# A change to a kernel

A Trainium2 kernel in Tile for eight cores. Each change is traced through the code before it is run; then its result is given, and at the end why.

## The inputs

From the reference program:

~~~python
D_MODEL = 1024
BATCH = 1
SEQ = 256
DEPTH = 2
SSM_WIDTH = D_MODEL // 2
SSM_GROUP = 16
SSM_GROUPS = SSM_WIDTH // SSM_GROUP
SSM_STATE = 64
DT_MIN = 1e-3
DT_MAX = 1e-1
N_Q_HEADS = 8
N_KV_HEADS = 2
HEAD_DIM = 64
GQA_GROUP = N_Q_HEADS // N_KV_HEADS
CMP_BLOCK = 32
CMP_STRIDE = 16
CMP_HIDDEN = 256
SEL_BLOCK = 64
N_SEL = 16
WINDOW = 512
Q_BLOCK = 128
ROPE_THETA = 10000.0
N_NSA_BRANCH = 3
D_FF = 2816
CONV_WIDTH = 3
RMS_EPS = 1e-6
NEG_INF = -1e30
FORCE_BONUS = 1e4
Q_WIDTH = N_Q_HEADS * HEAD_DIM
KV_WIDTH = N_KV_HEADS * HEAD_DIM
IN_SPLITS = (SSM_WIDTH, Q_WIDTH, KV_WIDTH, KV_WIDTH, KV_WIDTH, KV_WIDTH, KV_WIDTH, KV_WIDTH, N_Q_HEADS * N_NSA_BRANCH, D_MODEL, D_MODEL)
IN_WIDTH = sum(IN_SPLITS)
kernel_name = 'hybrid_s5_nsa_convffn'
~~~

The reference program's inputs, by name, type and shape, before any split over the cores:

~~~text
x: bfloat16 [1, 256, 1024]
norm_mix: bfloat16 [2, 1024]
w_in: bfloat16 [2, 1024, 3864]
ssm_a_re: bfloat16 [2, 32, 64]
ssm_a_im: bfloat16 [2, 32, 64]
ssm_log_dt: bfloat16 [2, 32]
ssm_b_re: bfloat16 [2, 32, 64, 16]
ssm_b_im: bfloat16 [2, 32, 64, 16]
ssm_c_re: bfloat16 [2, 32, 16, 64]
ssm_c_im: bfloat16 [2, 32, 16, 64]
ssm_d: bfloat16 [2, 512]
ssm_w_glu: bfloat16 [2, 512, 1024]
cmp_pe_k: bfloat16 [2, 32, 64]
cmp_w1_k: bfloat16 [2, 2048, 256]
cmp_b1_k: bfloat16 [2, 256]
cmp_w2_k: bfloat16 [2, 256, 64]
cmp_pe_v: bfloat16 [2, 32, 64]
cmp_w1_v: bfloat16 [2, 2048, 256]
cmp_b1_v: bfloat16 [2, 256]
cmp_w2_v: bfloat16 [2, 256, 64]
w_branch_ssm: bfloat16 [2, 512, 1024]
w_branch_nsa: bfloat16 [2, 512, 1024]
w_out: bfloat16 [2, 1024, 1024]
norm_ffn: bfloat16 [2, 1024]
w_ffn_in: bfloat16 [2, 1024, 5632]
ffn_conv_w: bfloat16 [2, 3, 2816]
ffn_conv_b: bfloat16 [2, 2816]
w_ffn_out: bfloat16 [2, 2816, 1024]
norm_final: bfloat16 [1024]
~~~

## The kernel

This version passes the check below. Parts that the changes do not touch are left out, as marked.

~~~python
import math
import numpy as np
import ml_dtypes
from concourse import mybir
import concourse.bass as bass
from concourse.kernels.custom_comms.mesh import tile_mesh_allgather_device, tile_mesh_alltoall_device
BF = mybir.dt.bfloat16
F32 = mybir.dt.float32
HF = mybir.dt.float16
ACT = mybir.ActivationFunctionType
ALU = mybir.AluOpType
AX = mybir.AxisListType
G8 = [list(range(8))]
NEG = -1e30
R8 = ("core_a", "core_b", "hbm")
R4 = ("core_b", "hbm")
MAGIC = 12582912.0
DEPTH = 1.6
DEPTH0 = 4.0
NWARM = 16
NWARM0 = 7
NWARM2 = 8
NWARM3 = 4
NWARM4 = 10
TWO_PI = 6.283185307179586
# ... lines 26 to 43 left out
def _consts():
    p = np.arange(128)
    ident = np.eye(128)
    R = np.zeros((128, 128))
# ... lines 48 to 67 left out
    cosT = np.tile(np.cos(ang).T, (4, 1))
    sinT = np.tile(np.sin(ang).T, (4, 1))
# ... lines 70 to 86 left out
    tt = np.tile(np.arange(256, dtype=np.float32)[None, :], (128, 1))
# ... lines 88 to 94 left out
def kernel(tc, ins, outs):
    nc = tc.nc
    out = outs[0]
    L = 2
    ET = mybir.EngineType
    c0n, cbn, off, crn, ctn, gmn = _consts()
    NCB = cbn.shape[1]
# ... lines 102 to 114 left out
    with tc.sbuf_pool(name="wp", bufs=1) as wp, tc.sbuf_pool(name="sp", bufs=1) as sp, \
# ... lines 116 to 118 left out
        def ps(shape=(128, 512), dt=F32, name="ps"):
            return pp.tile(list(shape), dt, name=name, tag="ps")
# ... lines 121 to 123 left out
        def dma(o, i, cost=0.8):
            d = nc.sync.dma_start(out=o, in_=i)
            while gates:
                tc.add_manual_dep(d.ins, gates.pop().ins.name,
                                  mybir.DependencyInfo(mybir.DependencyClass.Sync, mybir.DependencyReason.DATA), reason="gate")
            ahead = 0.0
            for prev, c in reversed(dmas):
                if ahead >= depth[0] - 0.01:
                    tc.add_manual_dep(d.ins, prev.ins.name,
# ... lines 133 to 137 left out
        def dma_s(o, i):
            return nc.sync.dma_start(out=o, in_=i)
        xin = sp.tile([32, 1024], BF, name="xin")
        dma(xin[:], ins["x"][0, bass.ds(pid * 32, 32), :], 0.2)
        c0 = wp.tile([128, 256], BF, name="c0")
        dma(c0[:], c0_d[:, :], 0.2)
        IDN, ONES = c0[:, 0:128], c0[:, 128:256]
        W = [dict() for _ in range(L)]
        for l in range(L):
            w = W[l]
            w["in"] = wp.tile([128, 8, 520], BF, name=f"win{l}")
            w["w1"] = wp.tile([128, 8, 256], BF, name=f"w1{l}")
            w["w2"] = wp.tile([128, 2, 2, 64], BF, name=f"w2{l}")
            w["g"] = wp.tile([128, 8, 256], BF, name=f"wg{l}")
        def win(l, kind):
            wi = ins["w_in"][l].rearrange("(k p) c -> p k c", p=128)
            t = W[l]["in"]
            o, off_, n = {"q": (0, pid * 64 + 512, 64), "kc": (64, kvh * 64 + 1024, 64), "ks": (128, kvh * 64 + 1280, 64),
                          "kw": (192, kvh * 64 + 1536, 64), "u": (256, pid * 64, 64), "vc": (320, kvh * 64 + 1152, 64),
                          "vs": (384, kvh * 64 + 1408, 64), "vw": (448, kvh * 64 + 1664, 64), "gt": (512, pid * 3 + 1792, 3)}[kind]
            dma(t[:, :, o:o + n], wi[:, :, bass.ds(off_, n)], 0.73 if n > 3 else 0.45)
        def load_w1(l, between=()):
            for kv, nme in enumerate("kv"):
                s = ins["cmp_w1_" + nme][l].rearrange("(s d) c -> d s c", d=64)
                dma(W[l]["w1"][64 * kv:64 * kv + 64], s, 0.73)
                if between:
                    between[kv]()
        def load_w2(l, only=None):
            for kv, nme in enumerate("kv"):
                if only not in (None, kv):
                    continue
                dma_s(W[l]["w2"][:, kv], ins["cmp_w2_" + nme][l].rearrange("(s h) d -> h s d", h=128))
        def load_g(l, ks=(0, 4)):
            wi = ins["w_in"][l].rearrange("(k p) c -> p k c", p=128)
            for kk in ks:
                dma(W[l]["g"][:, kk:kk + 4, :], wi[:, kk:kk + 4, bass.ds(pid * 256 + 1816, 256)], 0.73)
        def load_big(l, names, between=None):
            for nme, src, kt in (("glu", "ssm_w_glu", 4), ("bn", "w_branch_nsa", 4), ("bs", "w_branch_ssm", 4), ("out", "w_out", 8)):
                if nme not in names:
                    continue
                W[l][nme] = wp.tile([128, kt, 1024], BF, name=f"w{nme}{l}", tag=f"w{nme}")
                s = ins[src][l].rearrange("(k p) c -> p k c", p=128)
                for k in range(kt):
                    dma(W[l][nme][:, k:k + 1, :], s[:, k:k + 1, :])
                    if between:
                        between.pop(0)()
        def load_fi(l, abs_):
            if abs_[0] == 0:
                W[l]["fi"] = wp.tile([128, 8, 2, 352], BF, name=f"wfi{l}", tag="wfi")
            s = ins["w_ffn_in"][l].rearrange("(k p) c -> p k c", p=128)
            for ab in abs_:
                for kk in range(0, 8, 4):
                    dma(W[l]["fi"][:, kk:kk + 4, ab, :], s[:, kk:kk + 4, bass.ds(pid * 352 + 2816 * ab, 352)], 1.09)
        def load_fo(l, fs):
            if fs[0] == 0:
                W[l]["fo"] = wp.tile([128, 3, 1024], BF, name=f"wfo{l}", tag="wfo")
            s = ins["w_ffn_out"][l]
            for f in fs:
                n = 128 if f < 2 else 96
                dma(W[l]["fo"][0:n, f, :], s[128 * f:128 * f + n])
        rowsA = sp.tile([16, 128], BF, name="rowsA")
        rowsS = sp.tile([8, 128], BF, name="rowsS")
        ldt = sp.tile([4, 2], BF, name="ldt")
        rowsL = sp.tile([4, 2, 64], BF, name="rowsL")
        pe_n = sp.tile([8, L, 128], BF, name="pe_n")
        Bn = sp.tile([128, 2, L, 2, 16], BF, name="Bn")
        Cn = sp.tile([64, 2, L, 64], BF, name="Cn")
        rowsB = sp.tile([8, 128], BF, name="rowsB")
        rowsD = sp.tile([2, 64], BF, name="rowsD")
# ... lines 207 to 213 left out
        ctt = wp.tile([128, 258], F32, name="ctt")
        dma(ctt[:], ct_d[:, :], 0.4)
        win(0, "kc")
        cr = wp.tile([128, 512], HF, name="cr")
        COS, SIN = cr[:, 0:256], cr[:, 256:512]
        cb = wp.tile([128, NCB], BF, name="cb")
        C = {k: cb[:, a:b] for k, (a, b) in off.items()}
        NC1 = off["cmk"][1]
        gmask = wp.tile([128, 8], F32, name="gmask")
        rows3 = sp.tile([48, 128], BF, name="rows3")
        nc.vector.memset(rows3[:], 0.0)
        def small3(i):
# ... lines 226 to 229 left out
            elif i < 5:
                f = i - 2
                n = 128 if f < 2 else 96
                dma_s(rows3[24 + 6 * f:30 + 6 * f, 0:n], ins["ffn_conv_w"].rearrange("l j c -> (l j) c")[:, 128 * f:128 * f + n])
            else:
                f = i - 5
                n = 128 if f < 2 else 96
                dma_s(rows3[42 + 2 * f:44 + 2 * f, 0:n], ins["ffn_conv_b"][:, 128 * f:128 * f + n])
        def gate(inst):
            gates.append(inst)
        def load_group0():
            def dma_b(ri):
                dma_s(Bn[:, ri], ins["ssm_b_" + ("re", "im")[ri]].rearrange("l (t g) p h -> (g p) l t h", t=2))
            def dma_c(ri):
                dma_s(Cn[:, ri], ins["ssm_c_" + ("re", "im")[ri]].rearrange("l g h p -> (g h) l p"))
# ... lines 245 to 268 left out
        dm = sp.tile([128, 1], F32, name="dm")
        nc.vector.memset(dm[:], 1.0)
        dmo = sp.tile([128, 1], F32, name="dmo")
        epst = sp.tile([128, 1], F32, name="epst")
        nc.vector.memset(epst[:], 1e-6)
        halfpi = sp.tile([128, 1], F32, name="halfpi")
        nc.vector.memset(halfpi[:], math.pi / 2)
        one1 = sp.tile([1, 1], F32, name="one1")
        nc.vector.memset(one1[:], 1.0)
        zero = sp.tile([128, 256], BF, name="zero")
        nc.gpsimd.memset(zero[:], 0.0)
        cs_s, pcz, vcz, apad = [], [], [], []
        for l in range(L):
            for lst, shp, nme in ((cs_s, [128, 4, 16], "csend"), (pcz, [128, 2, 128], "pc"), (vcz, [128, 64], "vc"), (apad, [128, 3, 258], "apad")):
                t = sp.tile(shp, HF, name=f"{nme}{l}")
                nc.gpsimd.memset(t[:], 0.0)
                lst.append(t)
        def table(func):
            act(out=dmo[:], in_=dm[:], func=func)
        wps = pw.tile([128, 512], F32, name="wps")
        def warm(n):
            for _ in range(n):
                mm(wps[:, 0:256], lhsT=IDN, rhs=c0[:], start=True, stop=True)
        table(ACT.Sqrt)
        id16 = wp.tile([128, 128], HF, name="id16")
        nc.vector.tensor_copy(out=id16[:], in_=IDN)
        xT = rp.tile([128, 8, 32], F32, name="xT", tag="xT")
# ... lines 296 to 299 left out
        colA = wp.tile([128, 16], F32, name="colA")
# ... lines 301 to 303 left out
        class Rms:
            def __init__(self, gcol, name, dt=HF, rows=False):
                self.rows = rows
                self.gcol, self.name, self.dt = gcol, name, dt
                self.sq = [rp.tile([128, 4, 32], BF, name="sq", tag=f"sq{j}") for j in range(2)]
                self.xg = [rp.tile([128, 4, 32], dt if rows else F32, name="xg", tag=f"xg{j}") for j in range(2)]
                self.s = ps((32, 1) if rows else (128, 32))
            def part(self, k0, x):
                n = x.shape[1]
                self.pre(k0, x)
                self.acc(k0, n)
            def pre(self, k0, x):
                n = x.shape[1]
                j, o = k0 // 4, k0 % 4
                act(out=self.sq[j][:, o:o + n], in_=x, func=ACT.Square)
                tt_(out=self.xg[j][:, o:o + n], in0=x, in1=self.gcol[:, k0:k0 + n].unsqueeze(2).to_broadcast([128, n, 32]), op=ALU.mult)
            def acc(self, k0, n):
                for k in range(k0, k0 + n):
                    if self.rows:
                        mm(self.s[:], lhsT=self.sq[k // 4][:, k % 4, :], rhs=ONES[:, 0:1], start=k == 0, stop=k == 7)
                        continue
                    mm(self.s[:], lhsT=ONES, rhs=self.sq[k // 4][:, k % 4, :], start=k == 0, stop=k == 7)
            def finish(self, nwarm):
                warm(nwarm)
                rs = rp.tile([128, 32], F32, name="rs", tag="rs")
                act(out=rs[:], in_=self.s[:], func=ACT.Sqrt, scale=1.0 / 1024, bias=epst[:])
                nc.vector.reciprocal(out=rs[:], in_=rs[:])
                h = [sp.tile([128, 4, 32], self.dt, name=f"{self.name}{j}") for j in range(2)]
                for j in range(2):
                    self.last = tt_(out=h[j][:], in0=self.xg[j][:], in1=rs[:].unsqueeze(1).to_broadcast([128, 4, 32]), op=ALU.mult)
                return h
        def allgather_h(h, name):
            ha = [rp.tile([128, 4, 8, 32], HF, name=f"{name}{j}", tag=f"hT{j}") for j in range(2)]
            with tc.collective(replica_groups=G8, shared_outs=[ha[0][:], ha[1][:]], sems=2) as cc:
                incs = [cc.remote_dma_broadcast_einops(ha[j][:], h[j][:], remote_sem=cc.sems[j], repeat="R p k t -> S p k R t") for j in range(2)]
                for j in range(2):
                    cc.wait_inc(cc.sems[j], incs[j], acquire=[ha[j][:]])
            return lambda k: ha[k // 4][:, k % 4]
        rm = Rms(colA[:, 0:8], "h_m0")
        warm(4)
        for j in range(2):
            rm.part(4 * j, xT[:, 4 * j:4 * j + 4])
        cols2 = wp.tile([128, 12], F32, name="cols2")
        den = sp.tile([128, 4], F32, name="den")
        dtm = sp.tile([128, 4], F32, name="dtm")
        hm = rm.finish(8)
        hT = allgather_h(hm, "hT_m0")
        gate(rm.last)
        load_group0()
        nc.vector.tensor_copy(out=rowsL[:], in_=ldt[:].unsqueeze(2).to_broadcast([4, 2, 64]))
        pt2 = ps((128, 12), BF)
        nc.tensor.transpose(pt2[:, 0:8], rowsS[:], IDN[0:8, 0:8])
        nc.tensor.transpose(pt2[:, 8:12], rowsL[:].rearrange("a g p -> a (g p)"), IDN[0:4, 0:4])
        warm(NWARM0)
        nc.vector.tensor_copy(out=cols2[:], in_=pt2[:])
        table(ACT.Exp)
        sm = {}
        def S4(nme):
            if nme not in sm:
                sm[nme] = sp.tile([128, 4], F32, name="s4" + nme)
            return sm[nme][:]
# ... lines 365 to 378 left out
        SC = 6.2831845
# ... lines 380 to 383 left out
        BT, CT, DD = [None] * L, [None] * L, [None] * L
        def prep_tables(l):
            prep_tables_a(l, *prep_tables_d(l))
        def prep_tables_d(l):
            tb = wp.tile([128, 2, 3, 256], HF, name=f"tab{l}")
            ph = r1.tile([128, 2, 256], F32, name="ph", tag=f"ph{l}")
            pr = r1.tile([128, 2, 256], F32, name="pr", tag=f"pr{l}")
            for T in range(2):
                th = sm["th"][:, 2 * l + T:2 * l + T + 1]
                ts_(out=pr[:, T, :], in0=ctt[:, 0:256], scalar1=th, scalar2=MAGIC, op0=ALU.mult, op1=ALU.add)
            ts_(out=pr[:], in0=pr[:], scalar1=MAGIC, scalar2=None, op0=ALU.subtract)
            for T in range(2):
                th = sm["th"][:, 2 * l + T:2 * l + T + 1]
                stt_(out=ph[:, T, :], in0=ctt[:, 0:256], scalar=th, in1=pr[:, T, :], op0=ALU.mult, op1=ALU.subtract)
            return tb, ph, pr
        def prep_tables_a(l, tb, ph, pr):
            act(out=pr[:], in_=ph[:], func=ACT.Abs)
            act(out=tb[:, :, 1, :], in_=ph[:], func=ACT.Sin, scale=SC)
            act(out=tb[:, :, 0, :], in_=pr[:], func=ACT.Sin, scale=-SC, bias=halfpi[:])
            if l == 0:
                act(out=tb[:, :, 2, :], in_=ph[:], func=ACT.Sin, scale=-SC)
            tabs.append((tb[:, :, 0, :], tb[:, :, 1, :], tb[:, :, 2, :]))
        def prep_B(l, eng=nc.gpsimd):
            bb = rp.tile([128, 2, 2, 16], F32, name="bb", tag="bb")
            tmp = rp.tile([128, 2, 2, 16], F32, name="btmp", tag="btmp")
            blk = rp.tile([128, 2, 2, 64], HF, name="blk", tag="blk")
            bt = wp.tile([64, 2, 2, 128], HF, name=f"BT{l}")
# ... lines 411 to 423 left out
        def prep_B1(l, bb, blk, eng):
            for ri in range(2):
                eng.tensor_tensor(out=blk[:, :, ri, :].rearrange("p t (g h) -> p t g h", h=16),
                    in0=bb[:, ri].unsqueeze(2).to_broadcast([128, 2, 4, 16]),
                    in1=C["bm"].rearrange("p (t g h) -> p t g h", t=2, h=16), op=ALU.mult)
        def prep_B2(l, blk, bt):
            pt = ps((64, 4, 128), HF)
            for j in range(4):
                nc.tensor.transpose(pt[:, j, :], blk[:, j // 2, j % 2, :], id16[:])
            nc.vector.tensor_copy(out=bt[:].rearrange("p a b c -> p (a b) c"), in_=pt[:])
            BT[l] = bt
        def prep_colsD():
            pt = ps((64, 2), BF)
            nc.tensor.transpose(pt[:], rowsD[:], IDN[0:2, 0:2])
            nc.vector.tensor_copy(out=colsD[:], in_=pt[:])
        def prep_C(l):
            cblk = rp.tile([64, 2, 2, 128], BF, name="cblk", tag="cblk")
            for ri in range(2):
                for T in range(2):
                    stt_(out=cblk[:, T, ri, :].rearrange("p (g s) -> p g s", g=2),
                         in0=Cn[:, ri, l, :].unsqueeze(1).to_broadcast([64, 2, 64]), scalar=1.0 if ri == 0 else -1.0,
                         in1=C["cmk"].rearrange("p (t g s) -> p t g s", t=2, g=2)[0:64, T], op0=ALU.mult, op1=ALU.mult)
            dd = wp.tile([64, 64], BF, name=f"dd{l}")
            ts_(out=dd[:], in0=IDN[0:64, 0:64], scalar1=colsD[:, l:l + 1], scalar2=None, op0=ALU.mult)
            DD[l] = dd
            return cblk
        def prep_C2(l, cblk):
            ct_ = wp.tile([128, 2, 2, 64], BF, name=f"CT{l}")
            pt = ps((128, 4, 64), BF)
            for j in range(4):
                nc.tensor.transpose(pt[:, j, :], cblk[:, j // 2, j % 2, :], IDN[0:64, 0:64])
            nc.vector.tensor_copy(out=ct_[:].rearrange("p a b c -> p (a b) c"), in_=pt[:])
            CT[l] = ct_
        cols3 = wp.tile([128, 48], F32, name="cols3")
        colsB = wp.tile([128, 2, L, 2], F32, name="colsB")
        colsD = wp.tile([64, 2], F32, name="colsD")
        gid = wp.tile([128, 2, 128], HF, name="gid")
        def prep_small():
            pt = ps((128, 26), BF)
            nc.tensor.transpose(pt[:, 0:8], rowsB[:], IDN[0:8, 0:8])
            for l in range(L):
                nc.tensor.transpose(pt[:, 8 + 8 * l:16 + 8 * l], pe_n[:, l, :], IDN[0:8, 0:8])
            for l in range(L):
                peT = wp.tile([128, 8], F32, name=f"peT{l}")
                nc.vector.tensor_copy(out=peT[:], in_=pt[:, 8 + 8 * l:16 + 8 * l])
                W[l]["peT"] = peT
            nc.vector.tensor_copy(out=colsB[:].rearrange("p v l h -> p (v l h)"), in_=pt[:, 0:8])
        def prep_cols3():
            pt = ps((128, 48), BF)
            nc.tensor.transpose(pt[:], rows3[:], IDN[0:48, 0:48])
            nc.vector.tensor_copy(out=cols3[:], in_=pt[:])
        tq0 = prep_tables_d(0)
        gt_ = nc.gpsimd.tensor_tensor
        def coeffs():
            gt_(out=S4("abr"), in0=S4("mag"), in1=S4("cs"), op=ALU.mult)
            gt_(out=S4("abi"), in0=S4("mag"), in1=S4("sn"), op=ALU.mult)
            nc.gpsimd.tensor_scalar(out=S4("abr"), in0=S4("abr"), scalar1=1.0, scalar2=None, op0=ALU.subtract)
            gt_(out=S4("t3"), in0=S4("abr"), in1=lr, op=ALU.mult)
            gt_(out=S4("t4"), in0=S4("abi"), in1=li, op=ALU.mult)
            gt_(out=S4("t5"), in0=S4("abi"), in1=lr, op=ALU.mult)
            gt_(out=S4("t6"), in0=S4("abr"), in1=li, op=ALU.mult)
            gt_(out=S4("t3"), in0=S4("t3"), in1=S4("t4"), op=ALU.add)
            gt_(out=S4("t5"), in0=S4("t5"), in1=S4("t6"), op=ALU.subtract)
            gt_(out=S4("fr"), in0=S4("t3"), in1=den[:], op=ALU.mult)
            gt_(out=S4("fi"), in0=S4("t5"), in1=den[:], op=ALU.mult)
        coeffs()
        bx0 = prep_B(0, nc.vector)
        def projs(groups, hT, wt, rows=None):
            p = [ps((128, 256)) for _ in groups]
            def half(g, j):
                lo, hi = groups[g]
                for k in range(4 * j, 4 * j + 4):
                    mm(p[g][0:hi - lo, :], lhsT=wt[:, k, lo:hi], rhs=hT(k), start=k == 0, stop=k == 7)
            for g in range(len(groups)):
                half(g, 0)
            for g in range(len(groups)):
                half(g, 1)
            return p
        def proj(lo, hi, hT, wt):
            return projs([(lo, hi)], hT, wt)[0]
        for l in range(L):
# ... lines 505 to 509 left out
            uT = rp.tile([64, 256], HF, name="uT", tag="uT")
            act(out=uT[:], in_=pC[0:64, :], func=ACT.Copy)
            kvs = r1.tile([128, 15, 8], F32, name="kvs", tag="kvs")
            kvc = r1.tile([128, 15, 8], HF, name="kvc", tag="kvc")
            def mine(t):
                return t.rearrange("p (m e) -> p m e", e=8)[:, bass.ds(r4, 29), :][:, 0:29:2, :]
            act(out=kvs[64:128], in_=mine(pC[64:128, :]), func=ACT.Copy)
            pcA = rp.tile([128, 256], HF, name="rpc", tag="rpc")
            psA = rp.tile([128, 256], HF, name="rps", tag="rps")
            tt_(out=pcA[:], in0=pA[:], in1=COS, op=ALU.mult)
            tt_(out=psA[:], in0=pA[:], in1=SIN, op=ALU.mult)
            bs = [r1.tile([128, 2, 256], HF, name=f"bs{T}", tag=f"bs{T}") for T in range(2)]
            m1 = [r1.tile([128, 2, 256], HF, name=f"m1{T}", tag=f"m1{T}") for T in range(2)]
            m2 = [r1.tile([128, 2, 256], HF, name=f"m2{T}", tag=f"m2{T}") for T in range(2)]
            pcB = rp.tile([128, 256], HF, name="rpc", tag="rpc")
            psB = rp.tile([128, 256], HF, name="rps", tag="rps")
            def bproj(between=None):
                b_ = [ps((128, 2, 256)) for _ in range(2)]
                for T in range(2):
                    for ri in range(2):
                        mm(b_[T][:, ri, :], lhsT=BT[l][:, T, ri, :], rhs=uT[:], start=True, stop=True)
                act(out=bs[0][:], in_=b_[0][:], func=ACT.Copy)
                if between:
                    between()
                act(out=bs[1][:], in_=b_[1][:], func=ACT.Copy)
            def modulate(T, eng):
                t2_ = eng.tensor_tensor
                if T == 1:
# ... lines 538 to 542 left out
                    for o in ops[1:]:
                        tc.add_manual_dep(o.ins, sent[0].ins.name,
# ... lines 545 to 550 left out
            def addpe():
                nc.gpsimd.tensor_tensor(out=kvc[:], in0=kvs[:], in1=w["peT"][:].unsqueeze(1).to_broadcast([128, 15, 8]), op=ALU.add)
            def keyrope():
                qc = ps((128, 256))
                mm(qc[0:64, :], lhsT=C["SIk"], rhs=pcA[:], start=True, stop=False)
                mm(qc[0:64, :], lhsT=C["SRk"], rhs=psA[:], start=False, stop=True)
                act(out=kvs[0:64], in_=mine(qc[0:64, :]), func=ACT.Copy)
                if l > 0:
                    addpe()
            hid = rp.tile([128, 4, 16], HF, name="hid", tag="hid")
            h1 = rp.tile([128, 4, 16], F32, name="h1", tag="h1")
            h2 = rp.tile([128, 4, 16], F32, name="h2", tag="h2")
            h3 = rp.tile([128, 4, 16], F32, name="h3", tag="h3")
            csend = cs_s[l]
            crecv = sp.tile([128, 8, 4, 16], HF, name=f"crecv{l}")
            wv = [r1.tile([128, 2, 256], HF, name=f"wv{T}", tag=f"wv{T}") for T in range(2)]
            Q = r1.tile([128, 256], HF, name="Q", tag="Q")
            K = r1.tile([128, 256], HF, name="K", tag="K")
            def scan(T, ri):
                nc.vector.tensor_tensor_scan(out=wv[T][:, ri, :], data0=sm["mag"][:, 2 * l + T:2 * l + T + 1].to_broadcast([128, 256]),
                                             data1=m1[T][:, ri, :], initial=0.0, op0=ALU.mult, op1=ALU.add)
            def vproj(i):
                for k in range(8):
                    mm(vp[:, i, 0:131], lhsT=hT(k)[:, 4 * i:4 * i + 4, :].rearrange("p s t -> p (s t)"), rhs=wt[:, k, 384:515], start=k == 0, stop=k == 7)
            negm = [rp.tile([128, 1], F32, name=f"negm{j}", tag=f"negm{j}") for j in range(4)]
            negc = rp.tile([128, 2], F32, name="negc", tag="negc")
            sums = [rp.tile([128, 2], F32, name=f"sums{j}", tag=f"sums{j}") for j in range(2)]
            sumc = rp.tile([128, 2], F32, name="sumc", tag="sumc")
            P = [r1.tile([128, 384], HF, name=f"P{j}", tag=f"P{j}") for j in range(2)]
            V = r1.tile([128, 2, 128], HF, name="V", tag="V")
            gt = rp.tile([128, 2, 3], F32, name="gt", tag="gt")
            wts = [rp.tile([128, 2], F32, name=f"wts{j}", tag=f"wts{j}") for j in range(3)]
            gtc = rp.tile([128, 2], F32, name="gtc", tag="gtc")
            dg = [r1.tile([128, 2, 128], HF, name=f"dg{j}", tag=f"dg{j}") for j in range(3)]
            PT = [r1.tile([128, 384], HF, name=f"PT{j}", tag=f"PT{j}") for j in range(2)]
            PTc = r1.tile([128, 256], HF, name="PTc", tag="PTc")
            e1 = [r1.tile([128, 2, 256], HF, name=f"e1{j}", tag=f"e1{j}") for j in range(2)]
            e2 = [r1.tile([128, 2, 256], HF, name=f"e2{j}", tag=f"e2{j}") for j in range(2)]
            rng = ((0, 128), (128, 384))
            sent = []
            def compress():
# ... lines 592 to 597 left out
                if l == 0:
                    nc.vector.tensor_copy(out=csend[:, 0:2, 0:15], in_=hk[:, :, 0:15])
                else:
                    act(out=csend[:, 0:2, 0:15], in_=hk[:, :, 0:15], func=ACT.Copy)
                sent.append(nc.vector.tensor_copy(out=csend[:, 2:4, 0:15], in_=hv[:, :, 0:15]))
                tile_mesh_allgather_device(tc, crecv[:].rearrange("p r a n -> p r (a n)"), csend[:].rearrange("p a n -> p (a n)"), "R p f -> S p R f", replica_groups=G8)
            def hsum():
                hs = ps((128, 4, 16))
                for r in range(8):
                    mm(hs[:].rearrange("p a n -> p (a n)"), lhsT=gid[:, r // 4, :], rhs=crecv[:, r].rearrange("p a n -> p (a n)"), start=r == 0, stop=r == 7)
                b1 = colsB[:, :, l, :].unsqueeze(3).to_broadcast([128, 2, 2, 16])
                tt_(out=h1[:].rearrange("p (v h) n -> p v h n", v=2), in0=hs[:].rearrange("p (v h) n -> p v h n", v=2), in1=b1, op=ALU.add)
                tt_(out=h2[:], in0=h1[:], in1=h1[:], op=ALU.mult)
                stt_(out=h2[:], in0=h2[:], scalar=1.0 / 0.044715, in1=h1[:], op0=ALU.add, op1=ALU.mult)
                act(out=h3[:], in_=h2[:], func=ACT.Tanh, scale=0.7978845608028654 * 0.044715)
            def hidden():
                stt_(out=hid[:], in0=h3[:], scalar=1.0, in1=h1[:], op0=ALU.add, op1=ALU.mult)
            def qproj():
                qq = ps((128, 256))
                mm(qq[:], lhsT=C["SIq"], rhs=pcA[:], start=True, stop=False)
                mm(qq[:], lhsT=C["SRq"], rhs=psA[:], start=False, stop=True)
                act(out=Q[:], in_=qq[:], func=ACT.Copy, scale=0.125)
            def kproj():
                kk = ps((128, 256))
                mm(kk[:], lhsT=IDN, rhs=pcB[:], start=True, stop=False)
                mm(kk[:], lhsT=C["R"], rhs=psB[:], start=False, stop=True)
                act(out=K[:], in_=kk[:], func=ACT.Copy)
            def ropeB(pB):
                tt_(out=pcB[:], in0=pB[:], in1=COS, op=ALU.mult)
                tt_(out=psB[:], in0=pB[:], in1=SIN, op=ALU.mult)
            S = []
            def scores_mm():
                for b in range(2):
                    hs = slice(64 * b, 64 * b + 64)
                    s_ = ps((128, 384))
                    mm(s_[:], lhsT=IDN, rhs=C["mfull"], start=True, stop=False)
                    mm(s_[:, 0:128], lhsT=Q[hs, 0:128], rhs=K[hs, 0:128], start=False, stop=False)
                    mm(s_[:, 128:384], lhsT=Q[hs, 128:256], rhs=K[hs, 0:256], start=False, stop=True)
                    S.append(s_)
            def rowmaxes():
                for b in range(2):
                    for i in range(2):
                        a0, a1 = rng[i]
                        nc.vector.tensor_reduce(out=negm[2 * b + i][:], in_=S[b][:, a0:a1], axis=AX.X, op=ALU.max, negate=True)
            def expS(b):
                for i in range(2):
                    a0, a1 = rng[i]
                    act(out=P[b][:, a0:a1], in_=S[b][:, a0:a1], func=ACT.Exp, bias=negm[2 * b + i][:], accum_out=sums[b][:, i:i + 1])
            if l == 0:
# ... lines 647 to 671 left out
                scan(0, 1)
            else:
                bproj(keyrope)
                pB = proj(128, 256, hT, wt)
# ... lines 676 to 699 left out
            gsend = sp.tile([128, 8, 2, 32], HF, name=f"gsend{l}")
            pgs = []
            def pghalf(j, h):
                if h == 0:
                    pgs.append(ps((128, 256)))
                for k in range(4 * h, 4 * h + 4):
                    mm(pgs[j][:], lhsT=w["g"][:, k, 128 * j:128 * j + 128], rhs=hT(k), start=k == 0, stop=k == 7)
            def gtanh(j):
                act(out=gsend[:, :, j, :], in_=pgs[j][:].rearrange("p (s t) -> p s t", t=32), func=ACT.Tanh, scale=0.5)
# ... lines 709 to 721 left out
            kc = rp.tile([64, 16], HF, name="kc", tag="kc")
# ... lines 723 to 731 left out
            def diag(b):
                for i in range(2):
                    ts_(out=dg[b][:, i, :], in0=IDN, scalar1=wts[b][:, i:i + 1], scalar2=None, op0=ALU.mult)
            def ptrans(b):
                p_ = ps((128, 384))
                mm(p_[:, 0:128], lhsT=P[b][:, 0:128], rhs=dg[b][:, 0, :], start=True, stop=True)
                mm(p_[:, 128:256], lhsT=P[b][:, 128:256], rhs=dg[b][:, 1, :], start=True, stop=True)
                mm(p_[:, 256:384], lhsT=P[b][:, 256:384], rhs=dg[b][:, 1, :], start=True, stop=True)
                return p_
            def demod(T, eng):
                t2_ = eng.tensor_tensor
                if T == 0:
                    for ri in range(2):
                        t2_(out=e1[T][:, ri], in0=wv[T][:, ri], in1=ct[:, T, :], op=ALU.mult)
                else:
                    t2_(out=e1[T][:], in0=wv[T][:], in1=ct[:, T, :].unsqueeze(1).to_broadcast([128, 2, 256]), op=ALU.mult)
                t2_(out=e2[T][:, 0, :], in0=wv[T][:, 1, :], in1=nt[:, T, :], op=ALU.mult)
                t2_(out=e2[T][:, 1, :], in0=wv[T][:, 0, :], in1=st[:, T, :], op=ALU.mult)
# ... lines 750 to 772 left out
            nc.vector.tensor_copy(out=PT[0][:], in_=pt0[:])
            op = [ps((128, 128)) for _ in range(2)]
            yp = ps((64, 256))
            mm(yp[:], lhsT=DD[l][:], rhs=uT[:], start=True, stop=False)
            for T in range(2):
                for e in (e1, e2):
                    for ri in range(2):
                        mm(yp[:], lhsT=CT[l][:, T, ri, :], rhs=e[T][:, ri, :], start=False, stop=(T == 1 and ri == 1 and e is e2))
            pcT = ps((128, 256))
            for i in range(2):
                mm(pcT[:, 128 * i:128 * i + 128], lhsT=Pc[:, i, :], rhs=dg[2][:, i, :], start=True, stop=True)
            nc.vector.tensor_copy(out=PTc[:], in_=pcT[:])
            for i in range(2):
                for b in range(2):
                    vv = V[:, :, 64 * b:64 * b + 64]
                    if i == 0:
                        mm(op[i][64:128, :], lhsT=vv[:, 0], rhs=PT[b][:, 0:128], start=b == 0, stop=False)
                    else:
                        mm(op[i][64:128, :], lhsT=vv[:, 0], rhs=PT[b][:, 128:256], start=b == 0, stop=False)
                        mm(op[i][64:128, :], lhsT=vv[:, 1], rhs=PT[b][:, 256:384], start=False, stop=False)
            for i in range(2):
                mm(op[i][64:128, :], lhsT=vc[:], rhs=PTc[:, 128 * i:128 * i + 128], start=False, stop=True)
            if l > 0:
                pghalf(1, 0)
                pghalf(1, 1)
            snd = sp.tile([128, 8, 32], HF, name=f"snd{l}")
            act(out=snd[0:64].rearrange("p s t -> p (s t)"), in_=yp[:], func=ACT.Gelu_apprx_tanh)
            last = nc.vector.tensor_copy(out=snd[64:128, 0:4].rearrange("p s t -> p (s t)"), in_=op[0][64:128, :])
            act(out=snd[64:128, 4:8].rearrange("p s t -> p (s t)"), in_=op[1][64:128, :], func=ACT.Copy)
            rcv = sp.tile([128, 8, 32], HF, name=f"rcv{l}")
            tile_mesh_alltoall_device(tc, rcv[:], snd[:], replica_groups=G8)
            if l > 0:
                gtanh(0)
                gtanh(1)
            grecv = sp.tile([128, 8, 2, 32], HF, name=f"grecv{l}")
            tile_mesh_alltoall_device(tc, grecv[:].rearrange("p s g t -> p s (g t)"), gsend[:].rearrange("p s g t -> p s (g t)"), replica_groups=G8, stream="g")
            gate(last)
            load_fi(l, (0,))
            warm(NWARM3)
            if l == 0:
                prep_cols3()
            yk = rp.tile([128, 4, 32], HF, name="yk", tag="yk")
            ok = rp.tile([128, 4, 32], HF, name="ok", tag="ok")
            for hh in range(2):
                nc.vector.tensor_copy(out=yk[64 * hh:64 * hh + 64], in_=rcv[0:64, hh::2, :])
            for hh in range(2):
                act(out=ok[64 * hh:64 * hh + 64], in_=rcv[64:128, hh::2, :], func=ACT.Copy)
            z = ps((128, 8, 32))
            for m in (4, 5, 6, 7, 0, 1, 2, 3):
                for k in range(4):
                    mm(z[:, m, :], lhsT=w["glu"][:, k, 128 * m:128 * m + 128], rhs=yk[:, k, :], start=k == 0, stop=k == 3)
            yn = ps((128, 8, 32))
            for m in range(8):
                for k in range(4):
                    mm(yn[:, m, :], lhsT=w["bn"][:, k, 128 * m:128 * m + 128], rhs=ok[:, k, :], start=k == 0, stop=k == 3)
            zt = rp.tile([128, 4, 32], F32, name="zt", tag="zt")
            act(out=zt[:], in_=z[:, 4:8, :], func=ACT.Tanh, scale=0.5)
            table(ACT.Sqrt)
            zz = rp.tile([128, 4, 32], HF, name="zz", tag="zz")
            stt_(out=zz[:], in0=zt[:], scalar=1.0, in1=z[:, 0:4, :], op0=ALU.add, op1=ALU.mult)
            t2 = rp.tile([128, 8, 32], F32, name="t2", tag="t2")
            stt_(out=t2[:], in0=grecv[:, 4:8].rearrange("p s g t -> p (s g) t"), scalar=1.0, in1=yn[:], op0=ALU.add, op1=ALU.mult)
            xo = [ps((128, 4, 32)), ps((128, 4, 32))]
            for j in range(2):
                mm(xo[j][:].rearrange("p m t -> p (m t)"), lhsT=IDN, rhs=zero[:, 0:128], start=True, stop=False)
            t1 = rp.tile([128, 8, 32], F32, name="t1", tag="t1")
            mg = [rp.tile([128, 2, 32], HF, name="mg", tag=f"mg{q}") for q in range(4)]
            ysq = []
            for q in range(4):
                ys = ps((128, 2, 32))
                for m in range(2):
                    for k in range(4):
                        mm(ys[:, m, :], lhsT=w["bs"][:, k, 256 * q + 128 * m:256 * q + 128 * m + 128], rhs=zz[:, k, :], start=k == 0, stop=k == 3)
                ysq.append(ys)
            def t1q(q):
                stt_(out=t1[:, 2 * q:2 * q + 2], in0=grecv[:, q].rearrange("p g t -> p g t"), scalar=1.0, in1=ysq[q][:], op0=ALU.add, op1=ALU.mult)
            t1q(0)
            for q in range(4):
                if q < 3:
                    t1q(q + 1)
                tt_(out=mg[q][:], in0=t1[:, 2 * q:2 * q + 2], in1=t2[:, 2 * q:2 * q + 2], op=ALU.add)
            xT2 = rp.tile([128, 8, 32], F32, name="xT", tag="xT")
            rm = Rms(cols3[:, 8 * l:8 * l + 8], f"h_f{l}")
            for q in range(4):
                for j in range(2):
                    for k in (2 * q, 2 * q + 1):
                        for m in range(4):
                            mm(xo[j][:, m, :], lhsT=w["out"][:, k, 512 * j + 128 * m:512 * j + 128 * m + 128], rhs=mg[q][:, k % 2, :], start=False, stop=(k == 7 and m == 3))
            for j in range(2):
                sl = slice(4 * j, 4 * j + 4)
                stt_(out=xT2[:, sl], in0=xo[j][:], scalar=0.25, in1=xT[:, sl], op0=ALU.mult, op1=ALU.add)
            for j in range(2):
                rm.part(4 * j, xT2[:, 4 * j:4 * j + 4])
            xT = xT2
            load_fo(l, (0, 1))
            hf = rm.finish(NWARM)
            hT = allgather_h(hf, f"hT_f{l}")
            gate(rm.last)
            depth[0] = 2.4
            load_fi(l, (1,))
            load_fo(l, (2,))
            if l == 0:
                load_w1(1)
                load_w2(1)
                depth[0] = DEPTH
                for kd in ("u", "vc", "q", "kc", "ks", "kw"):
                    win(1, kd)
            table(ACT.Gelu_apprx_tanh)
            if l == 0:
                ts_(out=tabs[1][2], in0=tabs[1][1], scalar1=-1.0, scalar2=None, op0=ALU.mult)
                bx = prep_B(1)
                cx = prep_C(1)
            table(ACT.Gelu_apprx_tanh)
            ap_ = apad[l]
            cd = rp.tile([128, 3, 128], BF, name="cd", tag="cd")
            wc = 36 + 3 * l
            tt_(out=cd[:], in0=IDN.unsqueeze(1).to_broadcast([128, 3, 128]), in1=cols3[:, wc:wc + 3].unsqueeze(2).to_broadcast([128, 3, 128]), op=ALU.mult)
            def ffps(items):
                p = [ps((128, 256)) for _ in items]
                for j in range(2):
                    for g, (ab, f) in enumerate(items):
                        n = 128 if f < 2 else 96
                        for k in range(4 * j, 4 * j + 4):
                            mm(p[g][0:n, :], lhsT=w["fi"][:, k, ab, 128 * f:128 * f + n], rhs=hT(k), start=k == 0, stop=k == 7)
                return p
            pas = ffps([(0, 0), (0, 1)]) + ffps([(0, 2)])
            cv, hd = [], []
            ga = [r1.tile([128, 256], HF, name="ga", tag=f"ga{f}") for f in range(3)]
            for f in range(3):
                n = 128 if f < 2 else 96
                act(out=ap_[0:n, f, 2:258], in_=pas[f][0:n, :], func=ACT.Copy)
                wc = 24 + 6 * f + 3 * l
                if f == 2:
                    break
                c = r1.tile([128, 256], F32, name="cv", tag=f"cv{f}")
                ts_(out=c[0:n], in0=ap_[0:n, f, 2:258], scalar1=cols3[0:n, wc + 2:wc + 3], scalar2=cols3[0:n, 42 + 2 * f + l:43 + 2 * f + l], op0=ALU.mult, op1=ALU.add)
                for j in (1, 0):
                    stt_(out=c[0:n], in0=ap_[0:n, f, j:j + 256], scalar=cols3[0:n, wc + j:wc + j + 1], in1=c[0:n], op0=ALU.mult, op1=ALU.add)
                cv.append(c)
            for f in range(3):
                n = 128 if f < 2 else 96
                pb = ffps([(1, f)])[0]
                if f == 0:
                    pcv = ps((128, 256))
                    for j in range(3):
                        mm(pcv[0:96, :], lhsT=cd[0:96, j, 0:96], rhs=ap_[0:96, 2, j:j + 256], start=j == 0, stop=j == 2)
                    act(out=ga[0][:], in_=cv[0][:], func=ACT.Gelu_apprx_tanh)
                    act(out=ga[2][0:96], in_=pcv[0:96, :], func=ACT.Gelu_apprx_tanh, bias=cols3[0:96, 46 + l:47 + l])
                    act(out=ga[1][:], in_=cv[1][:], func=ACT.Gelu_apprx_tanh)
                h_ = r1.tile([128, 256], HF, name="hd", tag=f"hd{f}")
                tt_(out=h_[0:n], in0=ga[f][0:n], in1=pb[0:n, :], op=ALU.mult)
                hd.append(h_)
            xT2 = rp.tile([128, 8, 32], F32, name="xT", tag="xT")
            fsnd = [sp.tile([128, 8, 2, 32], HF, name=f"fsnd{l}{j}", tag=f"fsnd{j}") for j in range(4)]
            frcv = [sp.tile([128, 8, 2, 32], HF, name=f"frcv{l}{j}", tag=f"frcv{j}") for j in range(4)]
            def fout(p, m, fs):
                for f in fs:
                    n = 128 if f < 2 else 96
                    mm(p[:], lhsT=w["fo"][0:n, f, 128 * m:128 * m + 128], rhs=hd[f][0:n, :], start=f == 0, stop=f == 2)
            with tc.collective(replica_groups=G8, shared_outs=[t[:] for t in frcv], sems=4) as cc:
                incs = []
                po = [ps((128, 256)) for _ in range(4)]
                for m in range(4):
                    fout(po[m], m, (0, 1))
                for j in range(4):
                    for m in (2 * j, 2 * j + 1):
                        if m >= 4:
                            po.append(ps((128, 256)))
                        fout(po[m], m, (2,) if m < 4 else (0, 1, 2))
                    act(out=fsnd[j][:, :, 0, :], in_=po[2 * j][:].rearrange("p (s t) -> p s t", t=32), func=ACT.Copy)
                    last = nc.vector.tensor_copy(out=fsnd[j][:, :, 1, :], in_=po[2 * j + 1][:].rearrange("p (s t) -> p s t", t=32))
                    incs.append(cc.remote_dma_broadcast_einops(frcv[j][:].rearrange("p s m t -> p s (m t)"), fsnd[j][:].rearrange("p s m t -> p s (m t)"),
                                                               remote_sem=cc.sems[j], rearrange="R P S F -> S P R F"))
                for j in range(4):
                    cc.wait_inc(cc.sems[j], incs[j], acquire=[frcv[j][:]])
            table(ACT.Sqrt)
            if l == 0:
                gate(last)
                load_g(1, (0,))
                win(1, "vs")
                win(1, "vw")
                load_g(1, (4,))
            if l + 1 < L:
                rm = Rms(colA[:, 8:16], f"h_m{l + 1}")
            else:
                rm = Rms(cols3[:, 16:24], "h_fin", BF, True)
            fxs = [ps((128, 2, 32)) for _ in range(4)]
            ptf = []
            def rows(q):
                pt = ps((32, 2, 128), BF)
                for k in range(2):
                    nc.tensor.transpose(pt[:, k, :], rm.xg[q // 2][:, 2 * (q % 2) + k, :], IDN)
                ptf.append(pt)
            for j in range(4):
                fx = fxs[j]
                for r in range(8):
                    mm(fx[:], lhsT=IDN, rhs=frcv[j][:, r], start=r == 0, stop=r == 7)
                sl = slice(2 * j, 2 * j + 2)
                if j in (1, 2):
                    warm(2)
                tt_(out=xT2[:, sl], in0=fx[:], in1=xT[:, sl], op=ALU.add)
                if j > 0:
                    rm.pre(2 * j - 2, xT2[:, 2 * j - 2:2 * j])
            rm.pre(6, xT2[:, 6:8])
            if l + 1 == L:
                for q in range(3):
                    rows(q)
            warm(2)
            rm.acc(0, 8)
            xT = xT2
            if l + 1 < L:
                hm = rm.finish(9)
                prep_B2(1, *bx)
                prep_C2(1, cx)
                warm(7)
                hT = allgather_h(hm, f"hT_m{l + 1}")
                gate(rm.last)
                win(1, "gt")
                depth[0] = 2.4
                load_big(1, ("glu", "bn", "bs"))
                depth[0] = DEPTH
                load_big(1, ("out",))
                table(ACT.Exp)
        rsf = rp.tile([32, 1], F32, name="rsf", tag="rsf")
        act(out=rsf[:], in_=rm.s[:], func=ACT.Sqrt, scale=1.0 / 1024, bias=epst[0:32])
        rows(3)
        nc.vector.reciprocal(out=rsf[:], in_=rsf[:])
        osb = [sp.tile([32, 256], BF, name=f"osb{q}") for q in range(4)]
        oall = [wp.tile([32, 8, 256], BF, name=f"oall{q}", tag=("wout", "wglu", "wbn", "wbs")[q]) for q in range(4)]
        with tc.collective(replica_groups=G8, shared_outs=[t[:] for t in oall], sems=4) as cc:
            incs = []
            for q in range(4):
                pv_ = ptf[q][:].rearrange("p k c -> p (k c)")
                if q % 2:
                    ts_(out=osb[q][:], in0=pv_, scalar1=rsf[:], scalar2=None, op0=ALU.mult)
                else:
                    act(out=osb[q][:], in_=pv_, func=ACT.Copy, scale=rsf[:])
                incs.append(cc.remote_dma_broadcast_einops(oall[q][:], osb[q][:], remote_sem=cc.sems[q], repeat="R p f -> S p R f"))
            for q in range(4):
                cc.wait_inc(cc.sems[q], incs[q], acquire=[oall[q][:]])
        for q in range(4):
            (nc.sync if q % 2 == 0 else nc.scalar).dma_start(out=out[0].rearrange("(r p) c -> p r c", p=32)[:, :, 256 * q:256 * q + 256], in_=oall[q][:])
~~~

## The check

Each version is built for the chip and then run in the instruction-level simulator with its race detector on. The run must end, and the outputs must be finite and agree with the reference within bounds. A version can fail by a data race, a semaphore race, a deadlock, NaN or inf, wrong values, a read of memory that it has not written, or a refusal by the build. The simulator fills memory that was never written with NaN and refuses most reads of bytes that still belong to an earlier tile. Tile gives a tile its slot at its first write; tiles of one tag take their slots in the order in which the code first writes them, while other ready work may be reordered; a deadlock over slots is found when the kernel is built. The race detector takes semaphore waits and drains, with what follows from them, as order. Queue order serves between TensorE's matmuls and transposes, except in the row-tile case below; on another engine it does not order a compute instruction's write after an earlier compute instruction's read, whatever the distance. It also counts as data races, when nothing orders them, two engines on one PSUM bank and 32-partition quadrant, reads included; two matmuls from different row tiles of one tiling mode into one bank and quadrant; and two Pool instructions in which different Q7 cores both read or both write the same 16 partitions, the cores being counted from each operand's start partition. A wait on an engine's compute instruction covers its earlier compute instructions. Most reads of SBUF or PSUM bytes last written under another tensor's name are refused, padding included.

## Change 1, to the kernel above

~~~diff
--- before.py
+++ after.py
@@ -970,15 +970,18 @@
                 sl = slice(2 * j, 2 * j + 2)
                 if j in (1, 2):
                     warm(2)
+                if j == 3:
+                    rm.acc(0, 6)
                 tt_(out=xT2[:, sl], in0=fx[:], in1=xT[:, sl], op=ALU.add)
                 if j > 0:
                     rm.pre(2 * j - 2, xT2[:, 2 * j - 2:2 * j])
             rm.pre(6, xT2[:, 6:8])
             if l + 1 == L:
-                for q in range(3):
-                    rows(q)
-            warm(2)
-            rm.acc(0, 8)
+                rows(0)
+                rows(1)
+            else:
+                warm(2)
+            rm.acc(6, 2)
             xT = xT2
             if l + 1 < L:
                 hm = rm.finish(9)
@@ -995,6 +998,7 @@
                 table(ACT.Exp)
         rsf = rp.tile([32, 1], F32, name="rsf", tag="rsf")
         act(out=rsf[:], in_=rm.s[:], func=ACT.Sqrt, scale=1.0 / 1024, bias=epst[0:32])
+        rows(2)
         rows(3)
         nc.vector.reciprocal(out=rsf[:], in_=rsf[:])
         osb = [sp.tile([32, 256], BF, name=f"osb{q}") for q in range(4)]
@@ -1003,7 +1007,7 @@
             incs = []
             for q in range(4):
                 pv_ = ptf[q][:].rearrange("p k c -> p (k c)")
-                if q % 2:
+                if q % 2 == 0:
                     ts_(out=osb[q][:], in0=pv_, scalar1=rsf[:], scalar2=None, op0=ALU.mult)
                 else:
                     act(out=osb[q][:], in_=pv_, func=ACT.Copy, scale=rsf[:])
~~~

### Trace

1. The hunks, in order.
(a) In the `for j in range(4)` loop over `fxs`, `if j == 3: rm.acc(0, 6)` is added before the `tt_` that writes `xT2[:, sl]`. It touches `rm.s` (PSUM, tag "ps") and reads `rm.sq[0]` and `rm.sq[1]` (tags "sq0", "sq1").
(b) After the loop, the last layer issues `rows(0)` and `rows(1)` rather than three; `warm(2)` moves to the other layer; `rm.acc(0, 8)` becomes `rm.acc(6, 2)`.
(c) `rows(2)` is issued after the `act` that writes `rsf`.
(d) The parity test is swapped: q = 0, 2 go through `ts_`, and q = 1, 3 through `act`, from `ptf[q]` into `osb[q]`.

2. Hunk (a), what the matmuls read. `acc` runs `for k in range(k0, k0 + n)` and takes `self.sq[k // 4][:, k % 4, :]`. `rm.acc(0, 6)` gives k = 0, 1, 2, 3 from `sq[0]` columns 0 to 3, then k = 4, 5 from `sq[1]` columns 0 and 1. Each of the six is an operand of a matmul: `lhsT` when `rows` is true (l = 1), `rhs` when it is not (l = 0).

3. Who writes those columns? Only `pre` does: `act(out=self.sq[j][:, o:o + n], in_=x, func=ACT.Square)` with `j, o = k0 // 4, k0 % 4`. In the fx loop the call is `if j > 0: rm.pre(2 * j - 2, xT2[:, 2 * j - 2:2 * j])`. By hand:
- j = 0: fx[0] matmuls, `tt_` writes xT2[0:2], no `pre`.
- j = 1: fx[1], `warm(2)`, `tt_` writes xT2[2:4], `pre(0)` writes sq[0] columns 0, 1.
- j = 2: fx[2], `warm(2)`, `tt_` writes xT2[4:6], `pre(2)` writes sq[0] columns 2, 3.
- j = 3: fx[3] matmuls, then `rm.acc(0, 6)`, then `tt_` writes xT2[6:8], then `pre(4)`, which writes sq[1] columns 0, 1.
- after the loop: `pre(6)` writes sq[1] columns 2, 3.

4. Does something earlier fill sq[1] for k = 4 and 5? At the point of `acc(0, 6)` the `pre` calls made are `pre(0)` and `pre(2)` only, which cover k = 0 to 3. The call for k = 4, 5 is `pre(4)`, in the same trip but below `acc`. `rm` is a fresh object, made just above by `Rms(colA[:, 8:16], ...)` or `Rms(cols3[:, 16:24], "h_fin", BF, True)`, and its `__init__` calls `rp.tile([128, 4, 32], BF, name="sq", tag=f"sq{j}")` anew without writing. So `sq[1]` of this object has no write at all in code order before these two matmuls.

5. Could the dependency tracking push the matmuls behind `pre(4)`? Dependencies follow from accesses in the order they are traced. The matmul for k = 4 is traced first and finds no writer of this tile; the later `act` Square is then a write after a read, and would have to follow the matmul instead. So no edge rescues the order. Also, the tile gets its slot at its first write, which comes after this read, so at the read the tile has no bytes of its own. Whatever slot tag "sq1" has is memory of the earlier `Rms` object's `sq[1]` (that of `h_f0` or `h_f1`, written by `rm.part(4, ...)`), or memory not written. A read of either kind is refused; this is met first at l = 0, in `rm` for `h_m1`, on every schedule.

6. Is the sum otherwise sound? `start=k == 0` is at `acc(0, 6)` and `stop=k == 7` at `acc(6, 2)`, so `rm.s` has one group, with `start` only on its first matmul. `warm` writes `wps`, a tile in a separate pool, and the `rows` transposes write `ptf` tiles. Two live tiles never share a bank, so the interruption does not clear the `has_written` bits of `rm.s`, which the Trainium skill's page "PSUM — Partial Sum Buffer" says are cleared per bank and quadrant. For k = 6, 7 the columns come from `pre(6)`, placed above `acc(6, 2)`. This part closes; only k = 4, 5 are wrong.

7. PSUM slots of tag "ps". The first writes near the end at l = 1 now run fx0, fx1, fx2, fx3, `rm.s`, ptf0, ptf1, ptf2, ptf3. That is nine tiles, and the pool's `bufs` is in lines left out. The fx tiles are released by their `tt_`, which wait on nothing later, and `rm.s` is released by the `act` into `rsf`, whose inputs are `acc` and `epst`. ptf2 and ptf3 can take slots of fx tiles. No cycle shows from the printed lines.

8. Hunks (b) and (c). `rows(0)` and `rows(1)` read `rm.xg[0]` columns 0 to 3, written by `pre(0)` and `pre(2)`. `rows(2)` reads `rm.xg[1]` columns 0, 1, written by `pre(4)`, and `rows(3)` columns 2, 3 from `pre(6)`; both stand later in the code than their writers. The appends to `ptf` still run 0, 1, 2, 3, so `ptf[q]` holds quarter q. Moving `warm(2)` to the other layer drops only throwaway matmuls and no wait.

9. Hunk (d). `ts_(... scalar1=rsf[:] ...)` takes a [32, 1] fp32 scalar, and `act(... scale=rsf[:])` a per-partition scale; both forms were in use already, with q exchanged. VectorE and ScalarE may read bf16 from PSUM at an element-aligned address, as that same page says. `osb[q]` is SBUF. Nothing fails here.

10. Weighing. One fault stands, and it is certain: at j = 3 `rm.acc(0, 6)` feeds TensorE `sq[1]` columns 0 and 1 before `rm.pre(4, ...)` gives that tile its first write. The forecast is that the version does not pass and stops on a read of a tile that has not been written, whose slot is either unfilled or still the earlier tile's. A less likely form is that the read without an allocated slot is caught at the build, as a refusal or a slot deadlock; wrong values would need the read to be let through.

Verdict before the run: it reads memory that it has not written, or goes out of bounds (chance of passing: 3 in 100).

### Result

The version read memory that it had not written, or went out of bounds.

~~~text
concourse.bass_interp.WorkerFailure: Worker process crashed during simulation: 1 (exit code 1), 2 (exit code 1), 3 (exit code 1), 4 (exit code 1), 5 (exit code 1), 7 (exit code 1), 8 (exit code 1)
Worker 1 raised RuntimeError: Attempt to read data for sbuf tensor sq_1196 (id: 198) accessed memory that's potentially conflicting with
- sq_201 (line 308, id: 48)
(The other workers' errors are in this exception's `raised`, and on stderr.)
~~~

## Trying a fix

Steps 3 to 5 already found this fault. `sq_1196` (id 198) is the fresh `sq[1]` that `rm.acc(0, 6)` reads before its first write; `sq_201` (id 48, made at line 308) is an earlier `Rms` tile still owning those bytes. The six-matmul `acc` must follow `rm.pre(4, ...)`.

~~~diff
--- before.py
+++ after.py
@@ -971,9 +971,9 @@
                 if j in (1, 2):
                     warm(2)
-                if j == 3:
-                    rm.acc(0, 6)
                 tt_(out=xT2[:, sl], in0=fx[:], in1=xT[:, sl], op=ALU.add)
                 if j > 0:
                     rm.pre(2 * j - 2, xT2[:, 2 * j - 2:2 * j])
+                if j == 3:
+                    rm.acc(0, 6)
             rm.pre(6, xT2[:, 6:8])
             if l + 1 == L:
~~~

At j = 3, `pre(4)` now writes `sq[1]` columns 0 and 1 before `acc(0, 6)` reads them, and `acc(6, 2)` still follows `pre(6)`. The group keeps one start and one stop. First writes of tag "ps" keep their order: four fx tiles, `rm.s`, four ptf tiles. The `bufs` count is not printed, but fx slots free before ptf2 and ptf3 need them. The swapped engines are the remaining small risk, so a pass is likely. Chance of passing: 90 in 100.

The patched version passed the check.

The patched version passed, which confirms the order of `pre(4)` and `acc(0, 6)`; it was not run on a chip. The patch cures the fault and keeps the 6 and 2 split. Only k = 4 and 5 needed the move: `rm.acc(0, 4)` could have stayed above. The forecast's slot count guessed at the unprinted `bufs`. No run tested the swapped engines alone.

## Why change 1 failed

The rule is the stated check: a slot comes at the first write, and most reads of bytes that still belong to an earlier tile are refused, this matmul operand's among them. Before the change, `rm.acc(0, 8)` stood below `rm.pre(6, ...)`, so all eight squares had a traced writer.

A chip would be harmed too (not run): nothing in the code makes the matmuls await those squares, so they would add stale squares into `rm.s` and give a wrong norm.

The trace in hindsight. The forecast was right. Steps 3 and 4 decided it, by running the `pre` calls against k = 4 and 5. Step 5 guessed the owner of the old bytes: "(that of `h_f0` or `h_f1`...)". The low id 48 points rather to the first `Rms`, likely `h_m0`; the `bufs` of `rp` is in left-out lines. The result settles step 10's doubt between an unfilled slot and an earlier tile's: it was the latter, and the read got past the build. Step 7 rested on the unprinted `bufs` of tag "ps"; its nine tiles recount correctly, and the patched version shows no slot deadlock there. Its pass also bears out the conclusions of steps 6, 8 and 9 on the remaining hunks, run together. Steps 1 and 8 word one hunk wrongly: `warm(2)` after the loop ran in both layers before the change, so it does not move to the other layer but is dropped from the last one. Only throwaway matmuls go, as step 8 says.

To carry over. When a read, such as part of an accumulation, is moved earlier, list each index it reads and check that the producer call for that index still comes before it in program order, whether in the same trip, in an earlier one or before the loop.
